# A change to a kernel

A Trainium2 kernel in Tile. Each change is traced through the code before it is run; then its result is given, and at the end why.

## The inputs

From the reference program:

~~~python
D_MODEL = 1024
BATCH = 1
SEQ = 256
DEPTH = 2
N_MIXERS = 2
N_LAYERS_A = (DEPTH + 1) // 2
N_LAYERS_B = DEPTH // 2
A_HEADS = 16
A_HEAD_DIM = D_MODEL // A_HEADS
A_GROUPS = ((128, 1), (512, 4), (2048, 16))
A_N_GROUPS = len(A_GROUPS)
A_PAD = A_GROUPS[-1][0]
Q_BLOCK = 128
B_INNER = 2 * D_MODEL
B_HEADS = 4
B_HEAD_DIM = B_INNER // B_HEADS
B_CONV = 4
B_QKV_BLOCK = 4
B_CHUNK = 128
D_FF = 4 * D_MODEL
PLE_DIM = 256
EPS = 1e-6
NEG_INF = -1e30
kernel_name = 'hybrid_dilated_attn_mlstm_trunk'
_first_inputs = setup_inputs
~~~

The reference program's inputs, by name, type and shape:

~~~text
x: float32 [1, 256, 1024]
p: float32 [2, 1, 256, 256]
a_norm: float32 [1, 1024]
a_w_qkv: float32 [1, 1024, 9216]
a_q_gain: float32 [1, 3, 64]
a_k_gain: float32 [1, 3, 64]
a_w_o: float32 [1, 1024, 1024]
b_norm: float32 [1, 1024]
b_w_up: float32 [1, 1024, 4096]
b_conv_w: float32 [1, 4, 2048]
b_conv_b: float32 [1, 2048]
b_w_q: float32 [1, 512, 4, 4]
b_w_k: float32 [1, 512, 4, 4]
b_w_v: float32 [1, 512, 4, 4]
b_w_gate: float32 [1, 6144, 8]
b_b_gate: float32 [1, 8]
b_h_gain: float32 [1, 2048]
b_skip: float32 [1, 2048]
b_w_down: float32 [1, 2048, 1024]
mlp_norm: float32 [2, 1024]
mlp_w1: float32 [2, 1024, 4096]
mlp_w2: float32 [2, 4096, 1024]
ple_norm: float32 [2, 1024]
ple_w_gate: float32 [2, 1024, 1024]
ple_w_proj: float32 [2, 256, 1024]
~~~

## The kernel

This version passes the check below. Parts that the changes do not touch are left out, as marked.

~~~python
from contextlib import ExitStack
import numpy as np
import concourse.bass as bass
import concourse.bacc as bacc
import concourse.tile as tile
from concourse import mybir
from concourse.bass_utils import run_bass_kernel_spmd
F32 = mybir.dt.float32
F32R = mybir.dt.float32r
I32 = mybir.dt.int32
AF = mybir.ActivationFunctionType
ALU = mybir.AluOpType
AX = mybir.AxisListType
PSUM = bass.MemoryType.PSUM
D, S, P = 1024, 256, 128
KT = D // P
FF = 4 * D
NI = 2 * D
H, HD = 16, 64
GROUPS = ((128, 1), (512, 4), (2048, 16))
BH = 4
EPS = 1e-6
BIG = 1e30
RSQRT_MAGIC = 1597463007.0
UC = 2048
HU = 512
SC = 384
PI = np.array([16 * c + 4 * b + a for a in range(4) for b in range(4) for c in range(16)])
def _blocks(no, ks, singles=0):
    n = no - singles
    os = [(o, o + 1) for o in range(0, n, 2)] + [(o,) for o in range(n, no)]
    return [(b, list(ks)) for b in os]
def _qkv():
    out = []
    for qt in range(4):
        out += [(qt, ("qk", g)) for g in range(3)] + [(qt, ("v", 0))]
        if qt % 2 == 0:
            out.append((qt, ("v", 2)))
    return out
def _tiles(blocks):
    return [(o, k) for b, ks in blocks for k in ks for o in b]
B_PROJ = _blocks(8, range(2))
B_WOA = _blocks(8, range(6))
B_WOB = _blocks(8, range(6, 8), 2)
B_W1 = _blocks(32, range(8))
B_W2 = _blocks(8, range(32), 8)
B_GATE = _blocks(8, range(8), 2)
B_XM = _blocks(16, range(8))
B_Z = _blocks(4, range(8))
B_WD = (_blocks(8, range(8)), _blocks(8, range(8), 2))
SEQ = {}
UNITS = []
def _add(name, n):
    SEQ[name] = len(UNITS)
    UNITS.extend([name] * n)
_add("qkv", 36)
# ... lines 57 to 63 left out
CORE = (("z0", 2), ("z1", 2), ("z2", 2), ("z3", 2), ("wd0", 4), ("proj1", 1), ("wd1", 4))
# ... lines 65 to 69 left out
NU = len(UNITS)
PCOL = {}
# ... lines 72 to 76 left out
NP = _pc
RCOL = {"wkr": (0, 256), "g0": (256, 512), "g1": (768, 512), "g2": (1280, 512)}
NR = 1792
CCOL = {"tri": (0, 128), "mA": (128, 256), "m32": (384, 32)}
NC_ = 416
# ... lines 82 to 97 left out
def build(tc, a):
    nc = tc.nc
    ctx = ExitStack()
    with ctx:
        _build(ctx, tc, nc, a)
def _build(ctx, tc, nc, a):
    def pool(n, b=1, c=ctx, **k):
        if "space" not in k:
            k["reuse_waits"] = "tile"
        return c.enter_context(tc.tile_pool(name=n, bufs=b, **k))
    base = pool("base")
    rawp, hip, lop = pool("raw", 3), pool("hi", 3 * UC // HU), pool("lo", 3 * UC // HU)
    psa = pool("psa", 3, space=PSUM)
# ... lines 111 to 115 left out
    mm = nc.tensor.matmul
    raw, hi, lo = {}, {}, {}
    def dma(u):
        if u < NU:
            raw[u] = rawp.tile([P, UC], F32, name="raw")
            nc.sync.dma_start(raw[u], a["w"][u])
    def split(u, c, back=None):
        if u >= NU:
            return
        n = u, c * 512 // HU
        if c * 512 % HU == 0:
            hi[n] = hip.tile([P, HU], F32R, name="hi")
            lo[n] = lop.tile([P, HU], F32R, name="lo")
        s = slice(c * 512, c * 512 + 512)
        d = slice(c * 512 % HU, c * 512 % HU + 512)
        with tc.high_priority(offset=-(BACK if back is None else back)):
            act(hi[n][:, d], raw[u][:, s], AF.Copy)
            dve.tensor_tensor(lo[n][:, d], raw[u][:, s], hi[n][:, d], op=ALU.subtract)
    def weights(u, c, w):
        n, c = (u, c // HU), c % HU
        return hi[n][:, c:c + w], lo[n][:, c:c + w]
    CH = 512
    WARM = 9
    BACK = 100
    LQ, LS, LD = 7, 11, 4
    fill = {}
    clock = [0]
    ahead = [7]
    lead = [LQ]
    LV = 6
    LT = 3
    PX = 30
    SA = 2
    SB = 6
    DF = 3
    GT, HS, HO = (4, 6, 7), (6, 12, 18, 24), (0, 2, 5, 7)
    ST0 = 3.5
    ST1 = 1
    TQ = 4
    TA = (12, 7)
    def at(slot, f, *args):
        fill.setdefault(slot, []).append((f, args))
    def open_slot():
        u, c = divmod(clock[0], 4)
        while ahead[0] < clock[0] + lead[0]:
            ahead[0] += 1
            split(*divmod(ahead[0], 4))
        if c == 0:
            dma(u + LD)
        return u, c
    def close_slot():
        for f, args in fill.pop(clock[0], []):
            f(*args)
        clock[0] += 1
    xctx0 = ExitStack()
    x = pool("x0", c=xctx0, side="right").tile([P, KT, S], F32, name="x")
    prm = base.tile([P, NP], F32, name="prm")
    ident = base.tile([P, P], F32, name="ident")
    ones = base.tile([P, P], F32, name="ones")
    dve.memset(ones, 1.0)
    nc.sync.dma_start(prm, a["prm"])
    for u in range(2):
        raw[u] = rawp.tile([P, UC], F32, name="raw")
        for j in range(4):
            if u == 0:
                nc.sync.dma_start(x[:, 2 * j:2 * j + 2], a["x"][:, 2 * j:2 * j + 2])
            nc.sync.dma_start(raw[u][:, j * 512:(j + 1) * 512], a["w"][u, :, j * 512:(j + 1) * 512])
    nc.sync.dma_start(ident, a["eye"])
    first = base.tile([P, 1], F32, name="first")
    act(first, ones[:, 0:1], AF.Exp)
    warm = psm.tile([P, 512], F32, name="sm")
    for _ in range(WARM):
        mm(warm[:, 0:128], ones, ones, start=True, stop=True)
    def pr(n):
        o, w = PCOL[n]
        return prm[:, o:o + w]
    hA = [base.tile([P, KT, S], F32R, name=f"h{n}") for n in "hl"]
    sqp = pool("sq", 2)
    class Stats:
        def __init__(self):
            self.n = 0
        def add(self, xp):
            t = sqp.tile([P, 512], F32, name="sqa" if self.n == 0 else "sqt", bufs=1)
            act(t, xp.rearrange("p a b -> p (a b)"), AF.Square)
            if self.n == 0:
                self.acc = t
            else:
                dve.tensor_tensor(self.acc, self.acc, t, op=ALU.add)
            self.n += 1
        def total(self):
            self.s = sqp.tile([P, S], F32, name="ssum", bufs=1)
            dve.tensor_tensor(self.s, self.acc[:, 0:256], self.acc[:, 256:512], op=ALU.add)
            self.ps = psm.tile([P, 512], F32, name="sm")
            for b in range(2):
                mm(self.ps[:, 256 + b:257 + b], self.s[:, b * P:(b + 1) * P], ones[:, 0:1], start=True, stop=True)
        def ms_eps(self):
            v = sqp.tile([P, 2], F32, name="v")
            dve.tensor_scalar(v, self.ps[:, 256:258], 1.0 / D, EPS, op0=ALU.mult, op1=ALU.add)
            return v
    def rsqrt(y, v, shape):
        t = sqp.tile(shape, F32, name="rt")
        dve.tensor_scalar(y.bitcast(I32), v.bitcast(I32), -0.5, RSQRT_MAGIC, op0=ALU.mult, op1=ALU.add)
        for _ in range(3):
            dve.tensor_tensor(t, y, y, op=ALU.mult)
            dve.scalar_tensor_tensor(t, t, -0.5, v, op0=ALU.mult, op1=ALU.mult)
            dve.scalar_tensor_tensor(y, t, 1.5, y, op0=ALU.add, op1=ALU.mult)
    def spread(ps, col, out):
        dg = sqp.tile([P, 2, P], F32, name="dg", bufs=1)
        for b in range(2):
            dve.tensor_scalar(dg[:, b], ident, col[:, b:b + 1], None, op0=ALU.mult)
        for b in range(2):
            mm(ps[:, b * P:(b + 1) * P], ones, dg[:, b], start=True, stop=True)
        act(out, ps[:, 0:256], AF.Copy)
    def scaled(h, k, xk, g):
        act(h[0][:, k], xk, AF.Copy, scale=g[:, k:k + 1])
        dve.scalar_tensor_tensor(h[1][:, k], xk, g[:, k:k + 1], h[0][:, k], op0=ALU.mult, op1=ALU.subtract)
    def rstd_rows(st, power):
        rb = sqp.tile([P, S], F32, name="rb")
        def finish():
            v = st.ms_eps()
            r = sqp.tile([P, 2], F32, name="r")
            if power == 2:
                dve.reciprocal(r, v)
            else:
                rsqrt(r, v, [P, 2])
            spread(st.ps, r, rb)
        at(clock[0] + SA, st.total)
        at(clock[0] + SB, finish)
        return rb
    def stream(blocks, rhs, done, defer=0):
        i = 0
        for os, ks in blocks:
            n = len(os)
            acc = psa.tile([P, n, S], F32, name="acc")
            for k in ks:
                for q, o in enumerate(os):
                    if i % 4 == 0:
                        u, c = open_slot()
                    wh, wl = weights(u, (i % 16) * P, P)
                    h, l = rhs(k)
                    first, last = k == ks[0] and q == 0, k == ks[-1]
                    mm(acc[:, q], wh, h, start=first, stop=False, skip_group_check=n > 1)
                    mm(acc[:, q], wh, l, start=False, stop=False, skip_group_check=n > 1)
                    mm(acc[:, q], wl, h, start=False, stop=last, skip_group_check=n > 1)
                    if last and q == n - 1:
                        if defer and i < 16:
                            at(clock[0] + defer, done, os, acc)
                        else:
                            done(os, acc)
                    if i % 4 == 3:
                        close_slot()
                    i += 1
    def from_h(h):
        return lambda k: (h[0][:, k], h[1][:, k])
    actx = ExitStack()
    atp = pool("attn", c=actx)
    nd = atp.tile([P, 2, SC], F32, name="nd")
    nc.sync.dma_start(nd, a["nd"].rearrange("p (b n) -> p b n", b=2))
    dma(2)
    dma(3)
# ... lines 276 to 284 left out
    hW = [atp.tile([P, KT, P], F32R, name=f"hW{n}") for n in "hl"]
    epsx = atp.tile([P, 2], F32, name="epsx")
    rx = atp.tile([P, 4], F32, name="rx")
    kg = atp.tile([P, 3], F32, name="kg")
    kgain = atp.tile([P, 3, 8], F32, name="kgain")
# ... lines 290 to 292 left out
    def first_stats():
        st.total()
        sw = atp.tile([P, P], F32, name="sw")
        dve.tensor_copy(sw[:, 0:64], st.s[:, 192:256])
        dve.tensor_copy(sw[:, 64:128], st.s[:, 0:64])
        for n, t in ((2, st.s[:, 64:192]), (3, sw)):
            mm(st.ps[:, 256 + n:257 + n], t, ones[:, 0:1], start=True, stop=True)
        v = atp.tile([P, 4], F32, name="v4")
        dve.tensor_scalar(v, st.ps[:, 256:260], 1.0 / D, EPS, op0=ALU.mult, op1=ALU.add)
        dve.tensor_scalar(epsx, v[:, 0:2], EPS, None, op0=ALU.mult)
        rsqrt(rx, v, [P, 4])
    def wrap():
        for n in range(2):
            act(hW[n][:, :, 0:64], hA[n][:, :, 192:256], AF.Copy)
            act(hW[n][:, :, 64:128], hA[n][:, :, 0:64], AF.Copy)
    at(0, first_stats)
    at(8, wrap)
    pj = base.tile([P, KT, S], F32, name="pj")
    rep = pj.rearrange("p a b -> p (a b)")[:, 0:NR]
    mcomp = base.tile([P, 16, 4], F32, name="mcomp")
    wgX = base.tile([P, 16, 8], F32, name="wgX")
    wgM = base.tile([P, 16, 8], F32, name="wgM")
    def small_products():
        nc.sync.dma_start(rep, a["rep"])
        wq, wk, wv = (pr(n).rearrange("p (k j) -> p k j", j=4) for n in ("wq", "wk", "wv"))
        t2 = atp.tile([P, 16, 8], F32, name="t2")
        def contract(out, w, name, n, add=None):
            o, c = RCOL[name]
            r = rep[:, o:o + c].rearrange("p (k n j) -> p k n j", n=n, j=4)
            t = atp.tile([P, 16, 8, 4], F32, name="ct")[:, :, :n]
            for k in range(0, 16, 8):
                nc.gpsimd.tensor_tensor(t[:, k:k + 8], w[:, k:k + 8, None, :].to_broadcast([P, 8, n, 4]),
                                        r[:, k:k + 8], op=ALU.mult)
            for j in range(2):
                nc.gpsimd.tensor_tensor(t[:, :, :, j], t[:, :, :, j], t[:, :, :, j + 2], op=ALU.add)
            nc.gpsimd.tensor_tensor(out, t[:, :, :, 0], t[:, :, :, 1], op=ALU.add)
            if add is not None:
                nc.gpsimd.tensor_tensor(add, add, out, op=ALU.add)
        for n, c in enumerate(((mcomp, wq, "wkr", 4), (wgX, wq, "g0", 8), (t2, wk, "g1", 8, wgX), (wgM, wv, "g2", 8))):
            at(clock[0] + 4 * n + 1, contract, *c)
    at(44, small_products)
    oT = [atp.tile([P, KT, S], F32R, name=f"oT{n}") for n in "hl"]
    QT, KTt, VT = {}, {}, {}
    STAT = {}
    def qk_stats(b, acc):
        sq = atp.tile([P, 8, HD], F32, name="sqh")
        act(sq, acc.rearrange("p (h d) -> p h d", d=HD), AF.Square)
        if b == 0:
            STAT["ss"] = atp.tile([P, 2, 8], F32, name="ss", bufs=2)
        dve.tensor_reduce(STAT["ss"][:, b], sq, axis=AX.X, op=ALU.add)
    def qk_norm(accs):
        v = atp.tile([P, 2, 8], F32, name="vqk", bufs=2)
        dve.scalar_tensor_tensor(v, STAT["ss"], 1.0 / HD, epsx[:, :, None].to_broadcast([P, 2, 8]), op0=ALU.mult, op1=ALU.add)
        f = atp.tile([P, 2, 8], F32, name="fqk", bufs=2)
        rsqrt(f, v, [P, 2, 8])
        n = atp.tile([P, 2, 512], F32, name="nqk")
        for b in range(2):
            dve.tensor_tensor(n[:, b].rearrange("p (h d) -> p h d", d=HD), accs[b].rearrange("p (h d) -> p h d", d=HD),
                              f[:, b, :, None].to_broadcast([P, 8, HD]), op=ALU.mult)
        return n
    def qk_turn(qt, g, ty, n):
        ps = pst.tile([P, 2, S], F32, name="tp")
# ... lines 355 to 357 left out
        t = [atp.tile([P, 2, S], F32R if g == 0 else F32, name=f"t{ty}{g}{n}", bufs=2) for n in ("hl" if g == 0 else "h")]
# ... lines 359 to 370 left out
    def v_tile(qt, g):
        n, c = (0, 2) if g == 0 else (1, 4)
        if (qt, n) not in VT:
            VT[qt, n] = atp.tile([P, c, 256], F32, name=f"v{n}", bufs=1 + n)
        return VT[qt, n]
    def v_out(qt, g, b, acc):
        vt = v_tile(qt, g)
        if g == 0:
            act(vt[:, b], acc, AF.Copy, scale=rx[:, b:b + 1])
            return
        c = 2 * b + (g == 2)
        n = b + 2 * (g == 2)
        for r, c4 in ((slice(0, 64), c), (slice(64, 128), (c + 1) % 4)):
            act(vt[r, c4], acc[r], AF.Copy, scale=rx[r, n:n + 1])
    def qkv_block(qt, what, g):
        u0 = clock[0] // 4
        accs = []
        for i in range(8):
            open_slot()
            for j in (2 * i, 2 * i + 1):
                b, k = divmod(j, 8)
                if k == 0:
                    pl, nm = (pss, "sc") if qt == 0 and g == 0 and what == "qk" and b == 0 else (psa, "acc")
                    accs.append(pl.tile([P, 512], F32, name=nm))
                wh, wl = weights(u0 + k // 4, k % 4 * 512, 512)
                if (what, g) == ("v", 2):
                    hh, hl = (t[:, k] for t in hW) if b else (t[:, k, 64:192] for t in hA)
                else:
                    hh, hl = (t[:, k, b * P:(b + 1) * P] for t in hA)
                mm(accs[b], hh, wh, start=(k == 0), stop=False)
                mm(accs[b], hh, wl, start=False, stop=False)
                mm(accs[b], hl, wh, start=False, stop=(k == 7))
                if k == 7:
                    if what == "qk":
                        qk_stats(b, accs[b])
                    elif g == 0:
                        v_out(qt, 0, b, accs[b][:, 0:256])
                        v_out(qt, 1, b, accs[b][:, 256:512])
                    else:
                        v_out(qt, 2, b, accs[b][:, 0:256])
# ... lines 411 to 416 left out
    INST = {}
    def scores(qt, i):
# ... lines 419 to 421 left out
        two = [(slice(r * HD, r * HD + HD), pss.tile([P, 512], F32, name="sc")[:, 0:SC]) for r in range(2)]
        for q, k, first, last in ((qh, kh, True, False), (qh, kl, False, False), (ql, kh, False, True)):
# ... lines 424 to 432 left out
        for r in range(2):
            j, ps = 2 * pair + r, two[r][1]
            sc = atp.tile([P, SC], F32, name="scs", bufs=2)
            m = atp.tile([P, 4], F32, name="m", bufs=8)
# ... lines 437 to 441 left out
    def turn(qt, i):
        pe, m = INST[qt, i]
        dve.reciprocal(m[:, 3:4], m[:, 2:3])
        dve.tensor_scalar(pe, pe, m[:, 3:4], None, op0=ALU.mult)
        ps = pst.tile([P, 2, S], F32, name="tp")
        psf = ps.rearrange("p a b -> p (a b)")[:, 0:SC]
        for k in range(3):
            nc.tensor.transpose(psf[:, k * P:(k + 1) * P], pe[:, k * P:(k + 1) * P], ident)
        pt = atp.tile([P, SC], F32, name="pt", bufs=4)
        act(pt, psf, AF.Copy)
        INST[qt, i] = pt
    OS = {}
    def values(qt, i):
        pair, b = divmod(i, 2)
        if i == 0:
            OS[qt] = psm.tile([P, 2, S], F32, name="sm")
# ... lines 458 to 461 left out
        for n in range(2):
            for out, cols, pt in two:
                mm(out, VT[qt, 0][:, n, cols], pt[:, n * P:(n + 1) * P], start=(n == 0), stop=False, skip_group_check=True)
        for e in range(2):
            c = slice(64 * e, 64 * e + 64)
            for out, cols, pt in two:
                mm(out[:, c], VT[qt, 1][:, 2 * b + e, cols], pt[:, 256 + 64 * e:320 + 64 * e], start=False, stop=True,
                   skip_group_check=True)
    def heads_done(qt):
        k = slice(2 * qt, 2 * qt + 2)
        act(oT[0][:, k], OS[qt], AF.Copy)
        dve.tensor_tensor(oT[1][:, k], OS[qt], oT[0][:, k], op=ALU.subtract)
    def attend(qt, t0, step):
        for i in range(4):
            at(t0 + int((2 * i + 1) * step) + LV, values, qt, i)
        for i in range(4):
            for r in range(2):
                at(t0 + int((2 * i + r) * step) + LT, turn, qt, 4 * (i // 2) + 2 * r + i % 2)
        for i in range(4):
            at(t0 + int(2 * i * step), scores, qt, i)
        at(t0 + int(7 * step) + LV + 1, heads_done, qt)
    for qt, (what, g) in _qkv():
        if (what, g) == ("v", 0):
            attend(qt, clock[0] + TA[qt % 2], ST0 if qt < 3 else ST1)
        qkv_block(qt, what, g)
    lead[0] = LS
    def proj(layer, p, tags):
        ptile = p.tile([P, 2, S], F32, name="pT", tag=tags[0])
        nc.sync.dma_start(ptile, a["p"][layer])
        ph = [p.tile([P, 2, S], F32R, name=f"pT{n}", tag=tags[n]) for n in (1, 2)]
        def prep():
            act(ph[0], ptile, AF.Copy)
            dve.tensor_tensor(ph[1], ptile, ph[0], op=ALU.subtract)
        return prep, ph
    prep, ph = proj(0, atp, ("n0", "n1", "sqh"))
    prep()
    def span(os):
        return slice(os[0], os[-1] + 1)
    def proj_done(os, acc):
        act(pj[:, span(os)], acc, AF.Copy)
    stream(B_PROJ, from_h(ph), proj_done)
    def add_x(os, acc):
        with tc.high_priority(offset=PX):
            dve.tensor_tensor(x[:, span(os)], x[:, span(os)], acc, op=ALU.add)
    stream(B_WOA, from_h(oT), add_x)
    def next_h(os, h, g, stats, xx):
        for k in os:
            scaled(h, k, xx[:, k], pr(g))
        if os[-1] % 2:
            stats.add(xx[:, os[-1] - 1:os[-1] + 1])
    mst = Stats()
    def wob_done(os, acc):
        add_x(os, acc)
        next_h(os, hA, "gM0", mst, x)
    stream(B_WOB, from_h(oT), wob_done)
    actx.close()
    def mlp(layer, xx, h1, mst, hid, tmp, h2, g2, gst):
        def mid(os, acc):
            u = tmp.tile([P, 2, S], F32, name="u", bufs=2)
            act(u, acc, AF.Relu)
            s = tmp.tile([P, 2, S], F32, name="s", bufs=2)
            dve.tensor_tensor(s, u, u, op=ALU.mult)
            act(hid[0][:, span(os)], u, AF.Square)
            dve.tensor_tensor(hid[1][:, span(os)], s, hid[0][:, span(os)], op=ALU.subtract)
        r2 = rstd_rows(mst, 2)
        stream(B_W1, from_h(h1), mid)
        def fin(os, acc):
            t = tmp.tile([P, 2, S], F32, name="u", bufs=2)[:, 0]
            o = os[0]
            dve.tensor_tensor(t, acc[:, 0], r2, op=ALU.mult)
            dve.tensor_tensor(xx[:, o], xx[:, o], t, op=ALU.add)
            next_h(os, h2, g2, gst, xx)
        stream(B_W2, from_h(hid), fin)
    def gate(layer, h2, gst, tmp, finish):
        rb = rstd_rows(gst, 1)
        def done(os, acc):
            n = len(os)
            t = tmp.tile([P, 2, S], F32, name="u", bufs=2)[:, 0:n]
            dve.tensor_tensor(t, acc, rb[:, None, :].to_broadcast([P, n, S]), op=ALU.mult)
            g = tmp.tile([P, 2, S], F32, name="s", bufs=2)[:, 0:n]
            act(g, t, AF.Sigmoid)
            dve.tensor_tensor(t, g, pj[:, span(os)], op=ALU.mult)
            finish(os, t)
        stream(B_GATE, from_h(h2), done, DF)
    mctx = ExitStack()
    mp = pool("mlp0", c=mctx)
    hid = [mp.tile([P, 32, S], F32R, name=f"hid{n}") for n in "hl"]
    hgp = pool("hG", c=xctx0, side="right")
    hG = [hgp.tile([P, KT, S], F32R, name=f"hG{n}") for n in "hl"]
    gst = Stats()
    mlp(0, x, hA, mst, hid, mp, hG, "gP0", gst)
    mctx.close()
    xp1 = pool("x1")
    xn = xp1.tile([P, KT, S], F32, name="xn")
    hB = [xp1.tile([P, KT, S], F32R, name=f"hB{n}") for n in "hl"]
    mctx = ExitStack()
    mp = pool("gate0", c=mctx)
    ust = Stats()
    def finish0(os, t):
        for k, o in enumerate(os):
            dve.tensor_tensor(xn[:, o].rearrange("p (c b a) -> p a b c", c=16, b=4, a=4),
                              x[:, o].rearrange("p (a b c) -> p a b c", a=4, b=4, c=16),
                              t[:, k].rearrange("p (a b c) -> p a b c", a=4, b=4, c=16), op=ALU.add)
        next_h(os, hA, "gB", ust, xn)
    gate(0, hG, gst, mp, finish0)
    mctx.close()
    xctx0.close()
    x = xn
    lctx = ExitStack()
    lp = pool("lstm", c=lctx)
    cst = lp.tile([P, NC_], F32, name="cst")
    nc.sync.dma_start(cst, a["cst"])
    def cs(n):
        o, w = CCOL[n]
        return cst[:, o:o + w]
    xc = lp.tile([P, 16, S], F32, name="xc")
    V = lp.tile([P, 2, 16, 136], F32, name="V")
    SM = [lp.tile([P, 400], F32, name=f"S{h}") for h in range(4)]
    xctx = ExitStack()
    xp_ = pool("lstm_x", c=xctx)
# ... lines 582 to 584 left out
    urb = [rstd_rows(ust, 1)]
    U = {}
    def block_diag(k):
        bm = xp_.tile([P, P], F32, name="bm", bufs=4)
        bv = xp_.tile([P, 136], F32, name="bv", bufs=4)
        for t, w in ((bm, mcomp), (bv, wvc)):
            nc.gpsimd.tensor_tensor(t[:, 0:128].rearrange("p (n j) -> p n j", j=4),
                                    m32[:, :, None].to_broadcast([P, 32, 4]),
                                    w[:, k, None, :].to_broadcast([P, 32, 4]), op=ALU.mult)
        nc.gpsimd.tensor_copy(bv[:, 128:136], wgM[:, k])
        return bm, bv
    def v_proj(k, xm, bv):
        ps = pst.tile([P, 2, S], F32, name="tp")
        for b in range(2):
            mm(ps[:, b, 0:136], xm[:, k % 2, b * P:(b + 1) * P], bv, start=True, stop=True)
        act(V[:, :, k], ps[:, :, 0:136], AF.Copy)
    def u_proj(j, bms):
        h, kk = divmod(2 * j, 4)
        if kk == 0:
            U[h] = xp_.tile([P, 4, 264], F32, name="ut", bufs=2)
            nc.gpsimd.tensor_copy(U[h][:, :, 256:264], wgX[:, 4 * h:4 * h + 4])
        ps = pst.tile([P, 2, S], F32, name="tp")
        for i in range(2):
            mm(ps[:, i], bms[i], xc[:, 2 * j + i], start=True, stop=True)
        act(U[h][:, kk:kk + 2, 0:256], ps, AF.Copy)
    gacc = lp.tile([P, 2, 8], F32, name="gacc")
    def s_mat(h):
        ps = pss.tile([P, 512], F32, name="sc")
        for k in range(4):
            mm(ps[:, 0:264], xc[:, 4 * h + k, 0:128], U[h][:, k, :], start=(k == 0), stop=(k == 3))
        for k in range(4):
            mm(ps[:, 264:400], xc[:, 4 * h + k, 128:256], U[h][:, k, 128:264], start=(k == 0), stop=(k == 3))
        act(SM[h], ps[:, 0:400], AF.Copy)
        with tc.high_priority(offset=-200):
            for k in range(4 * h, 4 * h + 4):
                act(xc[:, k], xc[:, k], AF.Copy, scale=pr("sk")[:, k:k + 1])
        for b, c in ((0, 256), (1, 392)):
            dve.tensor_tensor(gacc[:, b], SM[h][:, c:c + 8], pr("bg") if h == 0 else gacc[:, b], op=ALU.add)
    def xm_done(os, acc):
        o = os[0]
        j = o // 2
        xm = xp_.tile([P, 2, S], F32, name="xm", bufs=3)
        dve.tensor_tensor(xm, acc, urb[0][:, None, :].to_broadcast([P, 2, S]), op=ALU.mult)
        y = xp_.tile([P, 2, S], F32, name="y", bufs=2)
        for i in range(2):
            act(y[:, i], xm[:, i], AF.Identity, scale=cw[:, o + i, 3:4], bias=pr("cb")[:, o + i:o + i + 1])
        for s in range(1, 4):
            for i in range(2):
                dve.scalar_tensor_tensor(y[:, i, s:], xm[:, i, :S - s], cw[:, o + i, 3 - s:4 - s], y[:, i, s:],
                                         op0=ALU.mult, op1=ALU.add)
        act(xc[:, o:o + 2], y, AF.Silu)
        bds = [block_diag(o + i) for i in range(2)]
        t = clock[0]
        at(t + 2, v_proj, o, xm, bds[0][1])
        at(t + 2, v_proj, o + 1, xm, bds[1][1])
        at(t + 4, u_proj, j, [b[0] for b in bds])
        if j % 2:
            at(t + 6, s_mat, j // 2)
    stream(B_XM, from_h(hA), xm_done, DF)
    gates = lp.tile([P, 2, 8], F32, name="gates")
    ai = lp.tile([P, 2, 4], F32, name="ai")
    em = lp.tile([P, 2, 4], F32, name="em")
    Mrow = lp.tile([4, S], F32, name="Mrow")
    gt = lambda n: lp.tile([P, 2, 4], F32, name=n)
    SMALL = {}
    def gates_a():
        vg = lp.tile([P, 2, 8], F32, name="vg")
# ... lines 652 to 657 left out
        act(e, af, AF.Exp, scale=-1.0)
# ... lines 659 to 670 left out
    def gates_b():
        lf = SMALL["lf"]
        ps = psm.tile([P, 512], F32, name="sm")
        mm(ps[:, 0:4], cs("tri"), lf[:, 0], start=True, stop=True)
        mm(ps[:, 4:8], ones, lf[:, 0], start=True, stop=False)
        mm(ps[:, 4:8], cs("tri"), lf[:, 1], start=False, stop=True)
        bs = gt("bs")
        dve.tensor_copy(bs.rearrange("p b h -> p (b h)"), ps[:, 0:8])
        dve.tensor_tensor(ai, gates[:, :, 0:4], bs, op=ALU.subtract)
        SMALL["bs"], SMALL["ps"] = bs, ps
    def gates_c():
        ps = SMALL["ps"]
        for b in range(2):
            nc.tensor.transpose(ps[0:4, 16 + b * P:16 + (b + 1) * P], ai[:, b], ident)
        arow = lp.tile([4, S], F32, name="arow")
        dve.tensor_copy(arow, ps[0:4, 16:16 + S])
        dve.tensor_tensor_scan(Mrow, arow, arow, -3e38, ALU.max, ALU.max)
    def gates_d():
        ps = SMALL["ps"]
        for b in range(2):
            nc.tensor.transpose(ps[:, 300 + 4 * b:304 + 4 * b], Mrow[:, b * P:(b + 1) * P], ident[0:4, 0:4])
        mt = gt("mt")
        dve.tensor_tensor(mt.rearrange("p b h -> p (b h)"), ps[:, 300:308],
                          SMALL["bs"].rearrange("p b h -> p (b h)"), op=ALU.add)
        act(em, mt, AF.Exp, scale=-1.0)
    at(clock[0] + 6, gates_a)
    SZ, HEAD = {}, {}
    zp = None
    def decay(h):
        ps = pst.tile([P, 2, S], F32, name="tp")
        mm(ps[:, 0], ident[0:4, h:h + 1].to_broadcast([4, P]), Mrow, start=True, stop=True)
        w = zp.tile([P, 384], F32, name="w", bufs=2)
# ... lines 703 to 707 left out
        p = zp.tile([P, 384], F32, name="p", bufs=2)
# ... lines 709 to 712 left out
    def memory(h):
        p = HEAD[h]["p"]
        sm = psm.tile([P, 512], F32, name="sm")
        mm(sm[:, 256:257], p[:, 0:128], ones[:, 0:1], start=True, stop=True)
        mm(sm[:, 257:258], p[:, 128:256], ones[:, 0:1], start=True, stop=False)
        mm(sm[:, 257:258], p[:, 256:384], ones[:, 0:1], start=False, stop=True)
        nums = []
        ss = None
        for j in range(2):
            ps = pss.tile([P, 512], F32, name="sc")
            for i in range(2):
                k = 4 * h + 2 * j + i
                mm(ps[:, i * S:(i + 1) * S], V[:, 0, k, 0:128], p[:, 0:256], start=True, stop=False)
                mm(ps[:, i * S + 128:(i + 1) * S], V[:, 1, k, 0:128], p[:, 256:384], start=False, stop=True)
            nums.append(ps)
            t = zp.tile([P, 512], F32, name=f"nsq{j}")
            act(t, ps, AF.Square)
            if j == 0:
                ss = t
            else:
                dve.tensor_tensor(ss, ss, t, op=ALU.add)
        s1 = zp.tile([P, S], F32, name="s1")
        dve.tensor_tensor(s1, ss[:, 0:256], ss[:, 256:512], op=ALU.add)
        HEAD[h].update(sm=sm, nums=nums, s1=s1)
    def factor(h):
# ... lines 738 to 740 left out
        dd, v, f = (zp.tile([P, 2], F32, name=n) for n in ("dd", "vv", "ff"))
        dve.scalar_tensor_tensor(dd, sm[:, 256:258], -1.0, em[:, :, h], op0=ALU.mult, op1=ALU.max)
        dve.tensor_tensor(dd, sm[:, 256:258], dd, op=ALU.max)
        dve.scalar_tensor_tensor(dd, dd, EPS, dd, op0=ALU.mult, op1=ALU.mult)
        dve.scalar_tensor_tensor(v, sm[:, 258:260], BH / NI, dd, op0=ALU.mult, op1=ALU.add)
        rsqrt(f, v, [P, 2])
        fb = zp.tile([P, S], F32, name="fb")
        spread(sm, f, fb)
        HEAD[h]["fb"] = fb
    def merge(h):
        fb, nums = HEAD[h]["fb"], HEAD[h]["nums"]
        o = [t[:, h % 2 * 4:h % 2 * 4 + 4] for t in (hA if h > 1 else hB)]
        for j in range(2):
            t = zp.tile([P, 2, S], F32, name="mt", bufs=2)
            for i in range(2):
                k = 4 * h + 2 * j + i
                act(t[:, i], nums[j][:, i * S:(i + 1) * S], AF.Copy, scale=pr("hg")[:, k:k + 1])
            dve.tensor_tensor(t, t, fb[:, None, :].to_broadcast([P, 2, S]), op=ALU.mult)
            dve.tensor_tensor(t, t, xc[:, 4 * h + 2 * j:4 * h + 2 * j + 2], op=ALU.add)
            dve.tensor_tensor(t, t, SZ[h][:, 2 * j:2 * j + 2], op=ALU.mult)
            act(o[0][:, 2 * j:2 * j + 2], t, AF.Copy)
            dve.tensor_tensor(o[1][:, 2 * j:2 * j + 2], t, o[0][:, 2 * j:2 * j + 2], op=ALU.subtract)
    def z_units(h, pool_):
        sz = SZ[h] = pool_.tile([P, 4, S], F32, name="sz", bufs=2 if h else 1)
        def done(os, acc):
            t = pool_.tile([P, 2, S], F32, name="zt", bufs=1)
            dve.tensor_tensor(t, acc, urb[0][:, None, :].to_broadcast([P, 2, S]), op=ALU.mult)
            act(sz[:, span(os)], t, AF.Silu)
        stream(B_Z, from_h(hA), done)
    mst = Stats()
    def down(n):
        def done(os, acc):
            add_x(os, acc)
            if n == 1:
                next_h(os, hB, "gM1", mst, x)
        stream(B_WD[n], from_h(hA if n else hB), done)
    def close_x():
        nonlocal zp
        xctx.close()
        zp = pool("lstm_z", c=lctx)
    for part, _ in CORE:
        if part == "z0":
# ... lines 783 to 788 left out
            for n, f in zip(GT, (gates_b, gates_c, gates_d)):
                at(t + n, f)
            for h in range(4):
                for n, f in zip(HO, (decay, memory, factor, merge)):
                    at(t + HS[h] + n, f, h)
        elif part[0] == "z":
            z_units(int(part[1]), zp)
        elif part == "proj1":
            prep, ph = proj(1, zp, ("nsq0", "nsq1", "zt"))
            prep()
            stream(B_PROJ, from_h(ph), proj_done)
        else:
            down(int(part[2]))
    lctx.close()
    mctx = ExitStack()
    mp = pool("mlp1", c=mctx)
    hid = [mp.tile([P, 32, S], F32R, name=f"hid{n}") for n in "hl"]
    gst = Stats()
    mlp(1, x, hB, mst, hid, mp, hA, "gP1", gst)
    def finish1(os, t):
        dve.tensor_tensor(t, x[:, span(os)], t, op=ALU.add)
        nc.sync.dma_start(a["out"][:, span(os)], t)
    gate(1, hA, gst, mp, finish1)
    mctx.close()
    assert not fill, fill
def _pack(w, tiles):
    t = [w[k * P:(k + 1) * P, o * P:(o + 1) * P] for o, k in tiles]
    t = np.stack(t, 1).reshape(P, -1, UC)
    return [t[:, i] for i in range(t.shape[1])]
def _feat(v):
    return np.ascontiguousarray(v.reshape(-1, P).T)
def _layout(i):
    qkv = i["a_w_qkv"][0].reshape(KT, P, 3, 3, 4, 256)
    units = []
    for qt, (what, g) in _qkv():
# ... lines 824 to 859 left out
    def blk(v):
        return v[0].reshape(16, P, 4).transpose(1, 0, 2).reshape(P, 64)
# ... lines 862 to 864 left out
    par = {
# ... lines 866 to 868 left out
        "qg": np.tile(i["a_q_gain"][0].T, (2, 1)), "kg": np.tile(i["a_k_gain"][0].T, (2, 1)),
        "isl": 2.0 ** ((2 * np.arange(8)[None] + np.arange(P)[:, None] // HD + 1) * 8.0 / H),
        "bg": np.tile(i["b_b_gate"][0][None], (P, 1)),
# ... lines 872 to 882 left out
def kernel(**inputs):
    arrays = _layout({k: np.asarray(v) for k, v in inputs.items()})
    nc = bacc.Bacc("TRN2", target_bir_lowering=False, num_devices=1)
    aps = {k: nc.dram_tensor(k, v.shape, F32, kind="ExternalInput").ap() for k, v in arrays.items()}
    aps["out"] = nc.dram_tensor("out", (P, KT, S), F32, kind="ExternalOutput").ap()
    with tile.TileContext(nc) as tc:
        build(tc, aps)
    r = run_bass_kernel_spmd(nc, [arrays], core_ids=[0])
    o = np.asarray(r.results[0]["out"])
    return np.ascontiguousarray(o.transpose(2, 1, 0).reshape(1, S, D))
~~~

## The check

Each version is built for the chip and then run in the instruction-level simulator with its race detector on. The run must end, and the outputs must be finite and agree with the reference within bounds. A version can fail by a data race, a semaphore race, a deadlock, NaN or inf, wrong values, a read of memory that it has not written, or a refusal by the build. The simulator fills memory that was never written with NaN and refuses most reads of bytes that still belong to an earlier tile. Tile gives a tile its slot at its first write; tiles of one tag take their slots in the order in which the code first writes them, while other ready work may be reordered; a deadlock over slots is found when the kernel is built.

## Change 1, to the kernel above

~~~diff
--- before.py
+++ after.py
@@ -26,10 +26,11 @@
 HU = 512
 SC = 384
 PI = np.array([16 * c + 4 * b + a for a in range(4) for b in range(4) for c in range(16)])
-def _blocks(no, ks, singles=0):
-    n = no - singles
-    os = [(o, o + 1) for o in range(0, n, 2)] + [(o,) for o in range(n, no)]
+def _blocks(no, ks, first=2):
+    os = [tuple(range(first))] + [(o,) for o in range(first, no)]
     return [(b, list(ks)) for b in os]
+def _pairs(no, ks):
+    return [((o, o + 1), list(ks)) for o in range(0, no, 2)]
 def _qkv():
     out = []
     for qt in range(4):
@@ -39,15 +40,15 @@
     return out
 def _tiles(blocks):
     return [(o, k) for b, ks in blocks for k in ks for o in b]
-B_PROJ = _blocks(8, range(2))
+B_PROJ = _pairs(8, range(2))
 B_WOA = _blocks(8, range(6))
-B_WOB = _blocks(8, range(6, 8), 2)
+B_WOB = _blocks(8, range(6, 8))
 B_W1 = _blocks(32, range(8))
-B_W2 = _blocks(8, range(32), 8)
-B_GATE = _blocks(8, range(8), 2)
+B_W2 = _blocks(8, range(32), 1)
+B_GATE = _blocks(8, range(8))
 B_XM = _blocks(16, range(8))
-B_Z = _blocks(4, range(8))
-B_WD = (_blocks(8, range(8)), _blocks(8, range(8), 2))
+B_Z = _blocks(4, range(8), 1)
+B_WD = (_blocks(8, range(8)), _blocks(8, range(8)))
 SEQ = {}
 UNITS = []
 def _add(name, n):
@@ -131,6 +132,9 @@
         with tc.high_priority(offset=-(BACK if back is None else back)):
             act(hi[n][:, d], raw[u][:, s], AF.Copy)
             dve.tensor_tensor(lo[n][:, d], raw[u][:, s], hi[n][:, d], op=ALU.subtract)
+    def parts(p, name, *shape, **k):
+        t = p.tile([P, 2, *shape], F32R, name=name, **k)
+        return [t, t[:, 0], t[:, 1]]
     def weights(u, c, w):
         n, c = (u, c // HU), c % HU
         return hi[n][:, c:c + w], lo[n][:, c:c + w]
@@ -147,7 +151,6 @@
     PX = 30
     SA = 2
     SB = 6
-    DF = 3
     GT, HS, HO = (4, 6, 7), (6, 12, 18, 24), (0, 2, 5, 7)
     ST0 = 3.5
     ST1 = 1
@@ -189,7 +192,7 @@
     def pr(n):
         o, w = PCOL[n]
         return prm[:, o:o + w]
-    hA = [base.tile([P, KT, S], F32R, name=f"h{n}") for n in "hl"]
+    hA = parts(base, "h", KT, S)
     sqp = pool("sq", 2)
     class Stats:
         def __init__(self):
@@ -227,8 +230,8 @@
             mm(ps[:, b * P:(b + 1) * P], ones, dg[:, b], start=True, stop=True)
         act(out, ps[:, 0:256], AF.Copy)
     def scaled(h, k, xk, g):
-        act(h[0][:, k], xk, AF.Copy, scale=g[:, k:k + 1])
-        dve.scalar_tensor_tensor(h[1][:, k], xk, g[:, k:k + 1], h[0][:, k], op0=ALU.mult, op1=ALU.subtract)
+        act(h[1][:, k], xk, AF.Copy, scale=g[:, k:k + 1])
+        dve.scalar_tensor_tensor(h[2][:, k], xk, g[:, k:k + 1], h[1][:, k], op0=ALU.mult, op1=ALU.subtract)
     def rstd_rows(st, power):
         rb = sqp.tile([P, S], F32, name="rb")
         def finish():
@@ -242,31 +245,49 @@
         at(clock[0] + SA, st.total)
         at(clock[0] + SB, finish)
         return rb
-    def stream(blocks, rhs, done, defer=0):
+    def stream(blocks, h, done):
         i = 0
         for os, ks in blocks:
-            n = len(os)
-            acc = psa.tile([P, n, S], F32, name="acc")
+            accs = [psa.tile([P, 2, S], F32, name="acc") for _ in os]
             for k in ks:
                 for q, o in enumerate(os):
                     if i % 4 == 0:
                         u, c = open_slot()
                     wh, wl = weights(u, (i % 16) * P, P)
-                    h, l = rhs(k)
-                    first, last = k == ks[0] and q == 0, k == ks[-1]
-                    mm(acc[:, q], wh, h, start=first, stop=False, skip_group_check=n > 1)
-                    mm(acc[:, q], wh, l, start=False, stop=False, skip_group_check=n > 1)
-                    mm(acc[:, q], wl, h, start=False, stop=last, skip_group_check=n > 1)
-                    if last and q == n - 1:
-                        if defer and i < 16:
-                            at(clock[0] + defer, done, os, acc)
-                        else:
-                            done(os, acc)
+                    acc, first, last = accs[q], k == ks[0], k == ks[-1]
+                    mm(acc.rearrange("p a b -> p (a b)"), wh, h[0][:, :, k], start=first, stop=False, skip_group_check=True)
+                    mm(acc[:, 0], wl, h[1][:, k], start=False, stop=last, skip_group_check=True)
+                    if last:
+                        done(o, acc)
                     if i % 4 == 3:
                         close_slot()
                     i += 1
-    def from_h(h):
-        return lambda k: (h[0][:, k], h[1][:, k])
+    def stream_pairs(blocks, h, done):
+        i = 0
+        for os, ks in blocks:
+            acc = psa.tile([P, 2, S], F32, name="acc")
+            for k in ks:
+                for q, o in enumerate(os):
+                    if i % 4 == 0:
+                        u, c = open_slot()
+                    wh, wl = weights(u, (i % 16) * P, P)
+                    first, last = k == ks[0] and q == 0, k == ks[-1]
+                    mm(acc[:, q], wh, h[1][:, k], start=first, stop=False, skip_group_check=True)
+                    mm(acc[:, q], wh, h[2][:, k], start=False, stop=False, skip_group_check=True)
+                    mm(acc[:, q], wl, h[1][:, k], start=False, stop=last, skip_group_check=True)
+                    if last and q == 1:
+                        done(os, acc)
+                    if i % 4 == 3:
+                        close_slot()
+                    i += 1
+    def late(t0, f, *args):
+        if clock[0] > t0 + SB:
+            f(*args)
+        else:
+            at(t0 + SB, f, *args)
+    def whole(out, acc):
+        act(out, acc[:, 1], AF.Copy)
+        dve.tensor_tensor(out, out, acc[:, 0], op=ALU.add)
     actx = ExitStack()
     atp = pool("attn", c=actx)
     nd = atp.tile([P, 2, SC], F32, name="nd")
@@ -303,8 +324,8 @@
         rsqrt(rx, v, [P, 4])
     def wrap():
         for n in range(2):
-            act(hW[n][:, :, 0:64], hA[n][:, :, 192:256], AF.Copy)
-            act(hW[n][:, :, 64:128], hA[n][:, :, 0:64], AF.Copy)
+            act(hW[n][:, :, 0:64], hA[n + 1][:, :, 192:256], AF.Copy)
+            act(hW[n][:, :, 64:128], hA[n + 1][:, :, 0:64], AF.Copy)
     at(0, first_stats)
     at(8, wrap)
     pj = base.tile([P, KT, S], F32, name="pj")
@@ -331,7 +352,7 @@
         for n, c in enumerate(((mcomp, wq, "wkr", 4), (wgX, wq, "g0", 8), (t2, wk, "g1", 8, wgX), (wgM, wv, "g2", 8))):
             at(clock[0] + 4 * n + 1, contract, *c)
     at(44, small_products)
-    oT = [atp.tile([P, KT, S], F32R, name=f"oT{n}") for n in "hl"]
+    oT = parts(atp, "oT", KT, S)
     QT, KTt, VT = {}, {}, {}
     STAT = {}
     def qk_stats(b, acc):
@@ -394,9 +415,9 @@
                     accs.append(pl.tile([P, 512], F32, name=nm))
                 wh, wl = weights(u0 + k // 4, k % 4 * 512, 512)
                 if (what, g) == ("v", 2):
-                    hh, hl = (t[:, k] for t in hW) if b else (t[:, k, 64:192] for t in hA)
+                    hh, hl = (t[:, k] for t in hW) if b else (t[:, k, 64:192] for t in hA[1:])
                 else:
-                    hh, hl = (t[:, k, b * P:(b + 1) * P] for t in hA)
+                    hh, hl = (t[:, k, b * P:(b + 1) * P] for t in hA[1:])
                 mm(accs[b], hh, wh, start=(k == 0), stop=False)
                 mm(accs[b], hh, wl, start=False, stop=False)
                 mm(accs[b], hl, wh, start=False, stop=(k == 7))
@@ -469,8 +490,8 @@
                    skip_group_check=True)
     def heads_done(qt):
         k = slice(2 * qt, 2 * qt + 2)
-        act(oT[0][:, k], OS[qt], AF.Copy)
-        dve.tensor_tensor(oT[1][:, k], OS[qt], oT[0][:, k], op=ALU.subtract)
+        act(oT[1][:, k], OS[qt], AF.Copy)
+        dve.tensor_tensor(oT[2][:, k], OS[qt], oT[1][:, k], op=ALU.subtract)
     def attend(qt, t0, step):
         for i in range(4):
             at(t0 + int((2 * i + 1) * step) + LV, values, qt, i)
@@ -488,81 +509,87 @@
     def proj(layer, p, tags):
         ptile = p.tile([P, 2, S], F32, name="pT", tag=tags[0])
         nc.sync.dma_start(ptile, a["p"][layer])
-        ph = [p.tile([P, 2, S], F32R, name=f"pT{n}", tag=tags[n]) for n in (1, 2)]
+        ph = parts(p, "pTp", 2, S, tag=tags[1])
         def prep():
-            act(ph[0], ptile, AF.Copy)
-            dve.tensor_tensor(ph[1], ptile, ph[0], op=ALU.subtract)
+            act(ph[1], ptile, AF.Copy)
+            dve.tensor_tensor(ph[2], ptile, ph[1], op=ALU.subtract)
         return prep, ph
-    prep, ph = proj(0, atp, ("n0", "n1", "sqh"))
+    prep, ph = proj(0, atp, ("sqh", "nqk"))
     prep()
     def span(os):
         return slice(os[0], os[-1] + 1)
     def proj_done(os, acc):
         act(pj[:, span(os)], acc, AF.Copy)
-    stream(B_PROJ, from_h(ph), proj_done)
-    def add_x(os, acc):
+    stream_pairs(B_PROJ, ph, proj_done)
+    def add_x(o, acc):
         with tc.high_priority(offset=PX):
-            dve.tensor_tensor(x[:, span(os)], x[:, span(os)], acc, op=ALU.add)
-    stream(B_WOA, from_h(oT), add_x)
-    def next_h(os, h, g, stats, xx):
-        for k in os:
-            scaled(h, k, xx[:, k], pr(g))
-        if os[-1] % 2:
-            stats.add(xx[:, os[-1] - 1:os[-1] + 1])
+            for n in range(2):
+                dve.tensor_tensor(x[:, o], x[:, o], acc[:, n], op=ALU.add)
+    stream(B_WOA, oT, add_x)
+    def next_h(k, h, g, stats, xx):
+        scaled(h, k, xx[:, k], pr(g))
+        if k % 2:
+            stats.add(xx[:, k - 1:k + 1])
     mst = Stats()
-    def wob_done(os, acc):
-        add_x(os, acc)
-        next_h(os, hA, "gM0", mst, x)
-    stream(B_WOB, from_h(oT), wob_done)
+    def wob_done(o, acc):
+        add_x(o, acc)
+        next_h(o, hA, "gM0", mst, x)
+    stream(B_WOB, oT, wob_done)
     actx.close()
     def mlp(layer, xx, h1, mst, hid, tmp, h2, g2, gst):
-        def mid(os, acc):
-            u = tmp.tile([P, 2, S], F32, name="u", bufs=2)
-            act(u, acc, AF.Relu)
-            s = tmp.tile([P, 2, S], F32, name="s", bufs=2)
-            dve.tensor_tensor(s, u, u, op=ALU.mult)
-            act(hid[0][:, span(os)], u, AF.Square)
-            dve.tensor_tensor(hid[1][:, span(os)], s, hid[0][:, span(os)], op=ALU.subtract)
+        half = {}
+        def mid(o, acc):
+            if o % 2 == 0:
+                half["u"] = tmp.tile([P, 2, S], F32, name="u", bufs=2)
+            u = half["u"]
+            whole(u[:, o % 2], acc)
+            if o % 2:
+                s = tmp.tile([P, 2, S], F32, name="s", bufs=2)
+                dve.scalar_tensor_tensor(s, u, 0.0, u, op0=ALU.max, op1=ALU.mult)
+                act(hid[1][:, o - 1:o + 1], s, AF.Copy)
+                dve.tensor_tensor(hid[2][:, o - 1:o + 1], s, hid[1][:, o - 1:o + 1], op=ALU.subtract)
         r2 = rstd_rows(mst, 2)
-        stream(B_W1, from_h(h1), mid)
-        def fin(os, acc):
+        stream(B_W1, h1, mid)
+        def fin(o, acc):
             t = tmp.tile([P, 2, S], F32, name="u", bufs=2)[:, 0]
-            o = os[0]
-            dve.tensor_tensor(t, acc[:, 0], r2, op=ALU.mult)
+            whole(t, acc)
+            dve.tensor_tensor(t, t, r2, op=ALU.mult)
             dve.tensor_tensor(xx[:, o], xx[:, o], t, op=ALU.add)
-            next_h(os, h2, g2, gst, xx)
-        stream(B_W2, from_h(hid), fin)
+            next_h(o, h2, g2, gst, xx)
+        stream(B_W2, hid, fin)
     def gate(layer, h2, gst, tmp, finish):
         rb = rstd_rows(gst, 1)
-        def done(os, acc):
-            n = len(os)
-            t = tmp.tile([P, 2, S], F32, name="u", bufs=2)[:, 0:n]
-            dve.tensor_tensor(t, acc, rb[:, None, :].to_broadcast([P, n, S]), op=ALU.mult)
-            g = tmp.tile([P, 2, S], F32, name="s", bufs=2)[:, 0:n]
+        def rest(o, t):
+            dve.tensor_tensor(t, t, rb, op=ALU.mult)
+            g = tmp.tile([P, 2, S], F32, name="s", bufs=2)[:, 0]
             act(g, t, AF.Sigmoid)
-            dve.tensor_tensor(t, g, pj[:, span(os)], op=ALU.mult)
-            finish(os, t)
-        stream(B_GATE, from_h(h2), done, DF)
+            dve.tensor_tensor(t, g, pj[:, o], op=ALU.mult)
+            finish(o, t)
+        t0 = clock[0]
+        def done(o, acc):
+            t = tmp.tile([P, S], F32, name="gt", bufs=3)
+            whole(t, acc)
+            late(t0, rest, o, t)
+        stream(B_GATE, h2, done)
     mctx = ExitStack()
     mp = pool("mlp0", c=mctx)
-    hid = [mp.tile([P, 32, S], F32R, name=f"hid{n}") for n in "hl"]
+    hid = parts(mp, "hid", 32, S)
     hgp = pool("hG", c=xctx0, side="right")
-    hG = [hgp.tile([P, KT, S], F32R, name=f"hG{n}") for n in "hl"]
+    hG = parts(hgp, "hG", KT, S)
     gst = Stats()
     mlp(0, x, hA, mst, hid, mp, hG, "gP0", gst)
     mctx.close()
     xp1 = pool("x1")
     xn = xp1.tile([P, KT, S], F32, name="xn")
-    hB = [xp1.tile([P, KT, S], F32R, name=f"hB{n}") for n in "hl"]
+    hB = parts(xp1, "hB", KT, S)
     mctx = ExitStack()
     mp = pool("gate0", c=mctx)
     ust = Stats()
-    def finish0(os, t):
-        for k, o in enumerate(os):
-            dve.tensor_tensor(xn[:, o].rearrange("p (c b a) -> p a b c", c=16, b=4, a=4),
-                              x[:, o].rearrange("p (a b c) -> p a b c", a=4, b=4, c=16),
-                              t[:, k].rearrange("p (a b c) -> p a b c", a=4, b=4, c=16), op=ALU.add)
-        next_h(os, hA, "gB", ust, xn)
+    def finish0(o, t):
+        dve.tensor_tensor(xn[:, o].rearrange("p (c b a) -> p a b c", c=16, b=4, a=4),
+                          x[:, o].rearrange("p (a b c) -> p a b c", a=4, b=4, c=16),
+                          t.rearrange("p (a b c) -> p a b c", a=4, b=4, c=16), op=ALU.add)
+        next_h(o, hA, "gB", ust, xn)
     gate(0, hG, gst, mp, finish0)
     mctx.close()
     xctx0.close()
@@ -620,11 +647,20 @@
                 act(xc[:, k], xc[:, k], AF.Copy, scale=pr("sk")[:, k:k + 1])
         for b, c in ((0, 256), (1, 392)):
             dve.tensor_tensor(gacc[:, b], SM[h][:, c:c + 8], pr("bg") if h == 0 else gacc[:, b], op=ALU.add)
-    def xm_done(os, acc):
-        o = os[0]
+    XM = {}
+    xm0 = clock[0]
+    def xm_done(o, acc):
         j = o // 2
-        xm = xp_.tile([P, 2, S], F32, name="xm", bufs=3)
-        dve.tensor_tensor(xm, acc, urb[0][:, None, :].to_broadcast([P, 2, S]), op=ALU.mult)
+        if o % 2 == 0:
+            XM[j] = xp_.tile([P, 2, S], F32, name="xm", bufs=3)
+        xm = XM[j]
+        whole(xm[:, o % 2], acc)
+        if o % 2 == 0:
+            return
+        late(xm0, xm_rest, o - 1, xm)
+    def xm_rest(o, xm):
+        j = o // 2
+        dve.tensor_tensor(xm, xm, urb[0][:, None, :].to_broadcast([P, 2, S]), op=ALU.mult)
         y = xp_.tile([P, 2, S], F32, name="y", bufs=2)
         for i in range(2):
             act(y[:, i], xm[:, i], AF.Identity, scale=cw[:, o + i, 3:4], bias=pr("cb")[:, o + i:o + i + 1])
@@ -640,7 +676,7 @@
         at(t + 4, u_proj, j, [b[0] for b in bds])
         if j % 2:
             at(t + 6, s_mat, j // 2)
-    stream(B_XM, from_h(hA), xm_done, DF)
+    stream(B_XM, hA, xm_done)
     gates = lp.tile([P, 2, 8], F32, name="gates")
     ai = lp.tile([P, 2, 4], F32, name="ai")
     em = lp.tile([P, 2, 4], F32, name="em")
@@ -717,6 +753,7 @@
         mm(sm[:, 257:258], p[:, 128:256], ones[:, 0:1], start=True, stop=False)
         mm(sm[:, 257:258], p[:, 256:384], ones[:, 0:1], start=False, stop=True)
         nums = []
+        sq = zp.tile([P, 2, 512], F32, name="nsq")
         ss = None
         for j in range(2):
             ps = pss.tile([P, 512], F32, name="sc")
@@ -725,7 +762,7 @@
                 mm(ps[:, i * S:(i + 1) * S], V[:, 0, k, 0:128], p[:, 0:256], start=True, stop=False)
                 mm(ps[:, i * S + 128:(i + 1) * S], V[:, 1, k, 0:128], p[:, 256:384], start=False, stop=True)
             nums.append(ps)
-            t = zp.tile([P, 512], F32, name=f"nsq{j}")
+            t = sq[:, j]
             act(t, ps, AF.Square)
             if j == 0:
                 ss = t
@@ -749,7 +786,7 @@
         HEAD[h]["fb"] = fb
     def merge(h):
         fb, nums = HEAD[h]["fb"], HEAD[h]["nums"]
-        o = [t[:, h % 2 * 4:h % 2 * 4 + 4] for t in (hA if h > 1 else hB)]
+        o = [t[:, h % 2 * 4:h % 2 * 4 + 4] for t in (hA if h > 1 else hB)[1:]]
         for j in range(2):
             t = zp.tile([P, 2, S], F32, name="mt", bufs=2)
             for i in range(2):
@@ -762,18 +799,22 @@
             dve.tensor_tensor(o[1][:, 2 * j:2 * j + 2], t, o[0][:, 2 * j:2 * j + 2], op=ALU.subtract)
     def z_units(h, pool_):
         sz = SZ[h] = pool_.tile([P, 4, S], F32, name="sz", bufs=2 if h else 1)
-        def done(os, acc):
-            t = pool_.tile([P, 2, S], F32, name="zt", bufs=1)
-            dve.tensor_tensor(t, acc, urb[0][:, None, :].to_broadcast([P, 2, S]), op=ALU.mult)
-            act(sz[:, span(os)], t, AF.Silu)
-        stream(B_Z, from_h(hA), done)
+        def done(o, acc):
+            if o % 2 == 0:
+                SZ["t"] = pool_.tile([P, 2, S], F32, name="zt", bufs=1)
+            t = SZ["t"]
+            whole(t[:, o % 2], acc)
+            if o % 2:
+                dve.tensor_tensor(t, t, urb[0][:, None, :].to_broadcast([P, 2, S]), op=ALU.mult)
+                act(sz[:, o - 1:o + 1], t, AF.Silu)
+        stream(B_Z, hA, done)
     mst = Stats()
     def down(n):
-        def done(os, acc):
-            add_x(os, acc)
+        def done(o, acc):
+            add_x(o, acc)
             if n == 1:
-                next_h(os, hB, "gM1", mst, x)
-        stream(B_WD[n], from_h(hA if n else hB), done)
+                next_h(o, hB, "gM1", mst, x)
+        stream(B_WD[n], hA if n else hB, done)
     def close_x():
         nonlocal zp
         xctx.close()
@@ -794,20 +835,20 @@
         elif part[0] == "z":
             z_units(int(part[1]), zp)
         elif part == "proj1":
-            prep, ph = proj(1, zp, ("nsq0", "nsq1", "zt"))
+            prep, ph = proj(1, zp, ("zt", "nsq"))
             prep()
-            stream(B_PROJ, from_h(ph), proj_done)
+            stream_pairs(B_PROJ, ph, proj_done)
         else:
             down(int(part[2]))
     lctx.close()
     mctx = ExitStack()
     mp = pool("mlp1", c=mctx)
-    hid = [mp.tile([P, 32, S], F32R, name=f"hid{n}") for n in "hl"]
+    hid = parts(mp, "hid", 32, S)
     gst = Stats()
     mlp(1, x, hB, mst, hid, mp, hA, "gP1", gst)
-    def finish1(os, t):
-        dve.tensor_tensor(t, x[:, span(os)], t, op=ALU.add)
-        nc.sync.dma_start(a["out"][:, span(os)], t)
+    def finish1(o, t):
+        dve.tensor_tensor(t, x[:, o], t, op=ALU.add)
+        nc.sync.dma_start(a["out"][:, o], t)
     gate(1, hA, gst, mp, finish1)
     mctx.close()
     assert not fill, fill
~~~

### Trace

1. Hunks in order.
- `_blocks` now gives one leading tuple of `first` outputs, then singles; `_pairs` keeps the old pairing for B_PROJ. Packing order of `UNITS` follows.
- `parts` makes one [P,2,...] F32R tile and returns [whole, hi, lo]; hA, oT, hid, hG, hB and ph use it, so index 0/1 becomes 1/2.
- `stream` gives each output its own "acc" bank, with one 512-column matmul for wh and one 256-column matmul for wl; `stream_pairs` is the old form.
- `late` and `whole` are new; `DF` and `from_h` go.
- `proj` uses tags ("sqh","nqk") and ("zt","nsq"); `memory` has one "nsq" tile.
- `mid`, `fin`, `gate`, `finish0`, `xm_done`, `z_units`, `down` and `finish1` take a single o; "gt" with bufs=3 is new.

2. Block lists. `_blocks(8, range(6))` gives (0,1),(2,),...,(7,): 12+6·6=48 tiles, 3 units. `_blocks(4, range(8), 1)` gives four singles, 32 tiles, 2 units, as `CORE` says. B_W2 with first=1 has 8·32=256 tiles, 16 units. Tile counts are as before. `_layout` is partly left out, so its use of `_tiles` cannot be read; the names and structure of the lists stand, including the pair in B_WD.

3. The wide matmul. `acc.rearrange("p a b -> p (a b)")` is [128,512] fp32, 2 KiB, one bank; the moving operand `h[0][:, :, k]` is [128,2,256], 512 columns, the maximum. For hid the middle step is 32·256=8192 elements, within 16 bits. Do the free sizes agree? 2·256=512, yes; they differ only in rank. The order of elements is hi columns, then lo columns, so acc[:,0]=wh·hi and acc[:,1]=wh·lo.

4. Accumulation bits. At k==ks[0] the wide matmul has start=True, which by the Trainium skill's PSUM page clears the bank's bits for the written quadrants and sets all 512 columns. The following `mm(acc[:, 0], wl, ...)` has start=False and adds to set columns. At middle k both add. In the first block two accumulators are open together, but `accs` holds two tiles, hence two banks, so one start cannot clear the other. At the last k only acc[:,0] gets stop=True. Does acc[:,1] lack an end? The same page says last_mm has no observable effect, and both calls carry `skip_group_check=True`. All three products are present.

5. PSUM slots. psa has 3. Block 0 takes two, o=2 the third, o=3 waits for acc 0, whose readers `whole` or `add_x` are written inline at its last k. No done call is deferred while holding a bank, unlike the removed `defer`. No cycle appears.

6. `whole`: ACT copies acc[:,1] to out, then DVE adds acc[:,0]. DVE reads `out`, which ACT wrote, so the two engines are ordered on that bank; DVE has one PSUM input. In `add_x` both reads are on DVE through x[:, o], with one PSUM input each. In block 0, o=0 is evacuated while PE still writes o=1: separate banks.

7. Index shift. `scaled` writes h[1], h[2] and subtracts h[1]. `wrap` reads hA[n+1], qkv uses hA[1:], heads_done writes oT[1], oT[2], `merge` slices [1:], `prep` writes ph[1], ph[2]. `stream_pairs` reads h[1], h[2]. The initial fill of hA lies in left-out lines; `scaled` is the printed routine for it. No printed use of h[0] as hi remains.

8. `gate` timing, t0 the first slot, 4 tiles a slot. o=0 and o=1 finish at tiles 14 and 15, slot 3; o=2 at tile 23, slot 5; o=3 at tile 31, slot 7. SB=6, so o=0..2 queue at t0+6 and o=3 runs at once. Is rb written first? `at(clock[0] + SB, finish)` was appended in `rstd_rows` before the stream, so finish runs first in that list. Three "gt" tiles wait, with bufs=3; the fourth is first written after rest(0..2) in code. Exactly enough. Last trip: o=7, slot 15, immediate.

9. B_XM: xm0 is the same clock as the `urb` call, since no stream lies between. o=0,1 end at slot 3; xm_rest(0) runs at slot 6 after finish. o=3 ends at slot 7: 7>6, immediate. These are the old times (3+DF=6, then 7). bm slots: j=2 at slot 11 reuses j=0's, read by u_proj at slot 10; bv of j=0 by v_proj at slot 8. xm: j=3 first written at slot 13 needs j=0's, free since slot 8. Last: o=15 at slot 31, s_mat(3) at slot 37, before gates_a at 38.

10. `mid`: even o takes "u" and fills u[:,0], odd o fills u[:,1], then max(u,0)·u = relu². hid[1] is its rounded copy and hid[2] the remainder. Both halves are written before the read. `z_units` does the same with "zt"; its "t" key does not meet the integer keys.

11. Stats: `next_h` adds at odd k over x[:, k-1:k+1], both updated. `total` comes two slots after the last stream, when all four adds are recorded.

12. Tags. "sqh" is 2 KiB and ptile 2 KiB; "nqk" is 4 KiB, pTp [P,2,2,256] 4 KiB. Could a pending qk_turn hold nqk? Part of qkv_block is left out; TQ=4 against the 8 slots of the last v block suggests it has run. In zp "nsq" is 4 KiB like pTp; memory(3) is queued at t+26, the start of t being left out, while proj1 comes after z0..z3 and wd0, 48 slots. In `memory` the next head's write to sq follows the s1 read.

13. Dependencies of the merged tiles. WOA reads k=0..5 across both halves while heads_done(3) writes 6:8. Even a bounding-range test gives edges only in code order: a wait, not a cycle.

14. Space in mlp1: raw+hi+lo 73728; base without prm 26912; sq about 8448; x1 24576; hid 65536; u and s 8192; gt 3072: 210464 bytes. About 212,800 bytes are usable, leaving about 2,300 bytes, some 580 columns, for prm. The printed names (wq, wk, wv 192, cw 64, several of 16 or 8) come to roughly 380 columns, 1.5 KiB. It fits by about 0.8 KiB, with NP itself left out. The attention and LSTM pools do not grow in the printed lines.

15. Weighing. No ordering, index or value fault was found. Riskiest new access: the read of acc[:,1] with no stop, closed by `skip_group_check=True` and the inert last_mm; second is the gt growth in mlp1, closed by the sum in step 14. The forecast is a pass.

Verdict before the run: it passes the check (chance of passing: 82 in 100).

### Result

The version passed the check. It also gave the right result on a Trainium2 chip.

## Why change 1 passed

A near version read memory that it had not written, or went out of bounds:

~~~text
RuntimeError: Attempt to read data for sbuf tensor rb_5404 (id: 999) accessed memory that's uninitialized
~~~

From that version to this one:

~~~diff
--- before.py
+++ after.py
@@ -152,5 +152,4 @@
     SA = 2
     SB = 6
-    DF = 3
     GT, HS, HO = (4, 6, 7), (6, 12, 18, 24), (0, 2, 5, 7)
     ST0 = 3.5
@@ -247,5 +246,5 @@
         at(clock[0] + SB, finish)
         return rb
-    def stream(blocks, h, done, defer=0):
+    def stream(blocks, h, done):
         i = 0
         for os, ks in blocks:
@@ -260,8 +259,5 @@
                     mm(acc[:, 0], wl, h[1][:, k], start=False, stop=last, skip_group_check=True)
                     if last:
-                        if defer and i < 16:
-                            at(clock[0] + defer, done, o, acc)
-                        else:
-                            done(o, acc)
+                        done(o, acc)
                     if i % 4 == 3:
                         close_slot()
@@ -285,4 +281,9 @@
                         close_slot()
                     i += 1
+    def late(t0, f, *args):
+        if clock[0] > t0 + SB:
+            f(*args)
+        else:
+            at(t0 + SB, f, *args)
     def whole(out, acc):
         act(out, acc[:, 1], AF.Copy)
@@ -559,7 +560,5 @@
     def gate(layer, h2, gst, tmp, finish):
         rb = rstd_rows(gst, 1)
-        def done(o, acc):
-            t = tmp.tile([P, 2, S], F32, name="u", bufs=2)[:, 0]
-            whole(t, acc)
+        def rest(o, t):
             dve.tensor_tensor(t, t, rb, op=ALU.mult)
             g = tmp.tile([P, 2, S], F32, name="s", bufs=2)[:, 0]
@@ -567,5 +566,10 @@
             dve.tensor_tensor(t, g, pj[:, o], op=ALU.mult)
             finish(o, t)
-        stream(B_GATE, h2, done, DF)
+        t0 = clock[0]
+        def done(o, acc):
+            t = tmp.tile([P, S], F32, name="gt", bufs=3)
+            whole(t, acc)
+            late(t0, rest, o, t)
+        stream(B_GATE, h2, done)
     mctx = ExitStack()
     mp = pool("mlp0", c=mctx)
@@ -645,4 +649,5 @@
             dve.tensor_tensor(gacc[:, b], SM[h][:, c:c + 8], pr("bg") if h == 0 else gacc[:, b], op=ALU.add)
     XM = {}
+    xm0 = clock[0]
     def xm_done(o, acc):
         j = o // 2
@@ -653,5 +658,7 @@
         if o % 2 == 0:
             return
-        o -= 1
+        late(xm0, xm_rest, o - 1, xm)
+    def xm_rest(o, xm):
+        j = o // 2
         dve.tensor_tensor(xm, xm, urb[0][:, None, :].to_broadcast([P, 2, S]), op=ALU.mult)
         y = xp_.tile([P, 2, S], F32, name="y", bufs=2)
@@ -670,5 +677,5 @@
         if j % 2:
             at(t + 6, s_mat, j // 2)
-    stream(B_XM, hA, xm_done, DF)
+    stream(B_XM, hA, xm_done)
     gates = lp.tile([P, 2, 8], F32, name="gates")
     ai = lp.tile([P, 2, 4], F32, name="ai")
~~~

The tightest place is the first read of `rb` in `gate`. `rstd_rows` queues `finish`, which writes `rb`, for slot t0+6 (`SB = 6`). With the new block list, outputs 0 and 1 end at tiles 14 and 15 (slot 3), output 2 at tile 23 (slot 5) and output 3 at tile 31 (slot 7). So output 2 completes before `rb` exists.

`late` closes this. For output 2 `clock[0] > t0 + SB` asks 5 > 6 (slots from t0), which is false, so `rest` is queued at t0+6, behind `finish`, which was appended to that slot earlier. Output 3 has 7 > 6 and runs at once.

The near version deferred by `if defer and i < 16`. Outputs 0 and 1 went to slot 3+3 = 6, but output 2 has i = 23, so `done` ran inline at slot 5 and issued `dve.tensor_tensor(t, t, rb, op=ALU.mult)` before any write of `rb`. The message names an uninitialised `rb_5404`. The message does not name the reader, but in the printed code this multiply is the only read of an `rb` tile written before its `finish`; the first gate most likely met it first.

The deciding rule comes from the code and the message: Tile orders accesses as they are written, so a read written before its producer waits for nothing. The separate "gt" tiles with `bufs=3` hold the three waiting outputs.

The trace in hindsight. Step 8 decided it: slots 3, 5 and 7 against t0+6, and `finish` ahead of `rest` in the same list. It closed exactly the read on which the near version failed, though step 15 ranked `acc[:,1]` without a stop, and the space for "gt", as the larger risks.

The result settles both of those doubts: the build accepted the space, and the simulator and chip outputs were right.

Step 14's sum recounts to 210464 bytes, about 2,300 below the usable space of about 212,800, but its 380 columns for `prm` were an estimate over left-out lines. Step 12's claim that `qk_turn` had run was also a guess, and it left the start of t open. Steps 2 and 7 relied on left-out parts of `_layout` and the initial fill of `hA`.

To carry over. When a change splits a pair of outputs into singles, recompute the slot at which each output completes, and check that every queued producer it reads, such as `rb`, is written earlier in code order; a deferral that covers only the first 16 tiles may no longer reach far enough.
